# A change to a kernel

A Trainium2 kernel in Tile. Each change is traced through the code before it is run; then its result is given, and at the end why.

## The inputs

From the reference program:

~~~python
D_MODEL = 1024
BATCH = 1
SEQ = 512
DEPTH = 2
N_EVEN = (DEPTH + 1) // 2
N_ODD = DEPTH // 2
D_A = D_MODEL // 2
A_CONV = 3
D_B = D_MODEL // 2
POOL_WINDOWS = (2, 4, 8, 16)
POOL_GROUPS = len(POOL_WINDOWS)
POOL_GC = D_B // POOL_GROUPS
EV_IN = 3 * D_A + D_B
EV_MIX = D_A + D_B
D_C = D_MODEL // 2
HEAD_DIM = 64
H_C = D_C // HEAD_DIM
Q_BLOCK = 128
D_D = D_MODEL // 2
D_CONV = 31
OD_IN = 3 * D_C + H_C + 2 * D_D
OD_MIX = D_C + D_D
D_FF = int(math.ceil((8 * D_MODEL / 3) / 256) * 256)
ALPHA = (2.0 * DEPTH) ** 0.25
BETA = (8.0 * DEPTH) ** -0.25
LN_EPS = 1e-5
kernel_name = "hybrid_shortconv_pool_fox_conformer_deepnorm"
_drawn_inputs = setup_inputs
def setup_inputs(seed: int = 0) -> dict:
    key = jax.random.key(seed)
    ks = jax.random.split(key, 24)
    f32 = jnp.float32
    nrm = lambda k, shape, s: jax.random.normal(k, shape, f32) * s
    x = jax.random.normal(ks[0], (BATCH, SEQ, D_MODEL), f32)
    ev_w_in = nrm(ks[1], (N_EVEN, D_MODEL, EV_IN), D_MODEL ** -0.5)
    ev_conv_w = nrm(ks[2], (N_EVEN, A_CONV, D_A), A_CONV ** -0.5)
    ev_pool_w = nrm(ks[3], (N_EVEN, POOL_GROUPS, POOL_GC, POOL_GC), POOL_GC ** -0.5)
    ev_pool_scale = 1.0 + nrm(ks[4], (N_EVEN, D_B), 0.1)
    ev_w_out = nrm(ks[5], (N_EVEN, EV_MIX, D_MODEL), EV_MIX ** -0.5 * BETA)
    col_scale = jnp.ones((OD_IN,), f32).at[2 * D_C:3 * D_C].set(BETA)
    od_w_in = nrm(ks[6], (N_ODD, D_MODEL, OD_IN), D_MODEL ** -0.5) * col_scale
    od_forget_b = jax.random.uniform(ks[7], (N_ODD, H_C), f32, 1.0, 4.0)
    od_dw_w = nrm(ks[8], (N_ODD, D_CONV, D_D), D_CONV ** -0.5)
    od_dw_b = nrm(ks[9], (N_ODD, D_D), 0.02)
    od_cn_g = 1.0 + nrm(ks[10], (N_ODD, D_D), 0.05)
    od_cn_b = nrm(ks[11], (N_ODD, D_D), 0.02)
    od_w_out = nrm(ks[12], (N_ODD, OD_MIX, D_MODEL), OD_MIX ** -0.5 * BETA)
    ln_mix_g = 1.0 + nrm(ks[13], (DEPTH, D_MODEL), 0.05)
    ln_mix_b = nrm(ks[14], (DEPTH, D_MODEL), 0.02)
    ln_ffn_g = 1.0 + nrm(ks[15], (DEPTH, D_MODEL), 0.05)
    ln_ffn_b = nrm(ks[16], (DEPTH, D_MODEL), 0.02)
    ffn_w_in = nrm(ks[17], (DEPTH, D_MODEL, 2 * D_FF), D_MODEL ** -0.5)
    ffn_w_out = nrm(ks[18], (DEPTH, D_FF, D_MODEL), D_FF ** -0.5 * BETA)
    return {"x": x, "ev_w_in": ev_w_in, "ev_conv_w": ev_conv_w, "ev_pool_w": ev_pool_w,
            "ev_pool_scale": ev_pool_scale, "ev_w_out": ev_w_out, "od_w_in": od_w_in,
            "od_forget_b": od_forget_b, "od_dw_w": od_dw_w, "od_dw_b": od_dw_b,
            "od_cn_g": od_cn_g, "od_cn_b": od_cn_b, "od_w_out": od_w_out,
            "ln_mix_g": ln_mix_g, "ln_mix_b": ln_mix_b, "ln_ffn_g": ln_ffn_g,
            "ln_ffn_b": ln_ffn_b, "ffn_w_in": ffn_w_in, "ffn_w_out": ffn_w_out}
def setup_inputs(seed=0):
    import zlib
    import numpy as np
    out = dict(_drawn_inputs(seed))
    spreads = {}
    factors = {'od_forget_b': 176.4, 'od_dw_b': 8.0, 'od_cn_g': 5.919, 'od_cn_b': 22.564}
    for name, (base, spread) in spreads.items():
        noise = np.random.default_rng([zlib.crc32(name.encode()), seed]).standard_normal(out[name].shape)
        drawn = base * np.exp(spread * noise) if base else spread * noise
        out[name] = __import__('jax').numpy.asarray(drawn.astype(out[name].dtype))
    for name, factor in factors.items():
        out[name] = (out[name] * factor).astype(out[name].dtype)
    return out
~~~

## The kernel

This version passes the check below. Parts that the changes do not touch are left out, as marked.

~~~python
import itertools
import math
from contextlib import ExitStack
import concourse.bass as bass
import concourse.tile as tile
from concourse import mybir
from concourse.masks import make_identity
from concourse._compat import with_exitstack
F32 = mybir.dt.float32
F32R = mybir.dt.float32r
BF16 = mybir.dt.bfloat16
AF = mybir.ActivationFunctionType
ALU = mybir.AluOpType
PSUM = bass.MemoryType.PSUM
P = 128
S = 512
NT = S // P
D = 1024
KD = D // P
DFF = 2816
NF = DFF // P
DH = 512
HD = 64
NH = 8
KCONV = 31
ALPHA = 4.0 ** 0.25
EPS = 1e-5
NEG = -1e30
WPAD = 104
CP = 900
WARM = 6
START = "x0 x1 w0G x2 x3 w1G"
SPLIT = [(0, 256), (256, 512)]
FIRST = 2
PLAIN = 4
PART = 12
SHIFT = 16
DFIRST = 2
DG = 1
XA = 2
XG = (3, 8)
FPOS = 3
GT = (0, 31, 0, 4)
PRE = "C Q0 A0 Q1 V00 V01 A1 V10 V11"
SEQ = "S0 F0 T0 S1 S2 F1 F2 W T1 F3"
CS = [(4, 0), (4, 6), (5, 0), (5, 6)]
CW = [(6, 1), (6, 3), (6, 7), (6, 9)]
ZV = "VVAA"
LAST = "-- 00 01 10 11 20 21 --"
PIECES = [(896, 1024), (0, 512), (512, 896)]
@with_exitstack
def trunk(ctx, tc, x, ev_w_in, ev_conv_w, ev_pool_w, ev_pool_scale, ev_w_out, od_w_in,
          od_forget_b, od_dw_w, od_dw_b, od_cn_g, od_cn_b, od_w_out,
          ln_mix_g, ln_mix_b, ln_ffn_g, ln_ffn_b, ffn_w_in, ffn_w_out, out):
    nc = tc.nc
    pool = lambda name, bufs=1, **kw: ctx.enter_context(tc.tile_pool(name=name, bufs=bufs, **kw))
    const = pool("const")
    res = pool("res")
    rawp = pool("raw", 3)
    wtp = pool("wt", 8)
    wk = pool("wk", 2)
    banks = pool("banks", 1, space=PSUM)
    BANKS = dict(fl=2, sc=2, py=1, cv=1, tp=2)
    turn = itertools.cycle(("fl", "fl", "sc", "sc", "py", "cv"))
    def psum(tag=None):
        tag = tag or next(turn)
        return banks.tile([P, 512], F32, tag=tag, name=tag, bufs=BANKS[tag])
    def tpsum():
        return psum("tp")
    f32 = lambda ap: ap.bitcast(F32)
    def split(hi, lo, src, eng=None):
        nc.scalar.activation(hi, src, AF.Copy)
        (eng or nc.vector).tensor_tensor(lo, src, f32(hi), op=ALU.subtract)
    def mm3(acc, lh, ll, rh, rl, start, stop):
        nc.tensor.matmul(acc, lh, rh, start=start, stop=False)
        nc.tensor.matmul(acc, lh, rl, start=False, stop=False)
        nc.tensor.matmul(acc, ll, rh, start=False, stop=stop)
    def load_split(src, shape, eng=None, where=None):
        where = where or [dict(pool_=wtp, tag="wt", bufs=8)] * 2
        raw = rawp.tile([P] + shape, F32, tag="raw", name="raw")
        nc.sync.dma_start(raw, src)
        hi, lo = (w["pool_"].tile(w.get("shape", [P] + shape), F32R, tag=w["tag"], name="w", bufs=w["bufs"])
                  for w in where)
        if "shape" in where[0]:
            hi, lo = (w[:, :1024].rearrange("p (a b) -> p a b", b=shape[1]) for w in (hi, lo))
        split(hi, lo, raw, eng)
        return hi, lo
    def load_cols(w, c0, **kw):
        return load_split(w[:, c0:c0 + P].rearrange("(k p) c -> p k c", p=P), [KD, P], **kw)
    def load_rows(w, kp, c0, **kw):
        return load_split(w[kp * 256:(kp + 1) * 256, c0:c0 + 512].rearrange("(k p) c -> p k c", p=P),
                          [2, 512], **kw)
    wk.tile([P, WPAD], F32, tag="pad", name="wpad", bufs=1)
    xs = [res.tile([P, D], F32, tag=f"x{t}", name=f"x{t}") for t in range(NT)]
    xh = res.tile([P, KD, S], F32R, tag="xh", name="xh")
    xl = res.tile([P, KD, S], F32R, tag="xl", name="xl")
    ident = const.tile([P, P], F32, tag="ident", name="ident")
    make_identity(nc, ident)
    warm = const.tile([P, 2], F32, tag="warm", name="warm")
    nc.vector.memset(warm, 0.0)
    nc.scalar.activation(warm[:, 1:2], warm[:, 0:1], AF.Copy)
    warmup = psum("cv")
    for _ in range(WARM):
        nc.tensor.matmul(warmup[:, :P], ident, ident, start=True, stop=True)
    def transpose_x(t, gbt=None, tags=("tp", "tp")):
        for half in range(2):
            tp = psum(tags[half])
            for j in range(4):
                k = half * 4 + j
                nc.tensor.transpose(tp[:, j * P:(j + 1) * P], xs[t][:, k * P:(k + 1) * P], ident)
            src = tp
            if gbt is not None:
                src = wk.tile([P, S], F32, tag="sg", name="xt")
                for j in range(4):
                    k = half * 4 + j
                    blk = slice(j * P, (j + 1) * P)
                    if j < XA:
                        nc.scalar.activation(src[:, blk], tp[:, blk], AF.Identity,
                                             scale=gbt[:, 0, k:k + 1], bias=gbt[:, 1, k:k + 1])
                    else:
                        nc.vector.tensor_scalar(src[:, blk], tp[:, blk], gbt[:, 0, k:k + 1], gbt[:, 1, k:k + 1],
                                                op0=ALU.mult, op1=ALU.add)
            dst = (slice(None), slice(half * 4, half * 4 + 4), slice(t * P, (t + 1) * P))
            split(xh[dst], xl[dst], src.rearrange("p (j q) -> p j q", q=P))
    def project(accs, ws, ranges):
        for a, b in ranges:
            for acc, (wh, wl) in zip(accs, ws):
                for k in range(KD):
                    mm3(acc[:, a:b], wh[:, k, :], wl[:, k, :], xh[:, k, a:b], xl[:, k, a:b],
                        k == 0, k == KD - 1)
    ALL = [(0, S)]
    EDGE = [(0, 3 * P), (3 * P, S)]
    neghalf = const.tile([P, 1], F32, tag="neghalf", name="neghalf")
    nc.gpsimd.memset(neghalf, -0.5)
    def rstd_of(mv):
        rs = wk.tile([P, 2], F32, tag="rs", name="rs", bufs=4)
        nc.vector.tensor_scalar(rs[:, 0:1], mv[:, 1:2], EPS, None, op0=ALU.add)
        nc.gpsimd.tensor_tensor(rs[:, 1:2], rs[:, 0:1], neghalf, op=ALU.pow)
        return rs[:, 1:2]
    def residual(t, cols, acc, st, alpha=ALPHA):
        xc = xs[t][:, cols]
        if alpha == 1.0:
            nc.vector.tensor_tensor(xc, xc, acc, op=ALU.add)
        else:
            nc.vector.scalar_tensor_tensor(xc, xc, alpha, acc, op0=ALU.mult, op1=ALU.add)
        if st is not None:
            nc.vector.bn_stats(st, xc)
    lnt = const.tile([P, 3, 2, KD], F32, tag="lnt", name="lnt")
    def ln_params():
        rows = wk.tile([6 * KD, S], F32, tag="sg", name="rows")[:, :P]
        for i, (g, b) in enumerate(((ln_mix_g[0], ln_mix_b[0]), (ln_ffn_g[0], ln_ffn_b[0]),
                                    (ln_mix_g[1], ln_mix_b[1]))):
            for n, v in enumerate((g, b)):
                nc.sync.dma_start(rows[(2 * i + n) * KD:(2 * i + n + 1) * KD, :], v.rearrange("(k p) -> k p", p=P))
        tp = tpsum()
        nc.tensor.transpose(tp[:, :6 * KD], rows, ident[:6 * KD, :6 * KD])
        nc.vector.tensor_copy(lnt, tp[:, :6 * KD].rearrange("p (i n k) -> p i n k", i=3, n=2))
    def affine_steps(g, b, eng):
        gb = [wtp.tile([P, D], F32, tag="wt", name="gb") for _ in range(2)]
        for dst, v in zip(gb, (g, b)):
            nc.sync.dma_start(dst, v.partition_broadcast(P))
        return [lambda t=t, cs=slice(c * 512, (c + 1) * 512), v=v, op=op:
                eng.tensor_tensor(xs[t][:, cs], xs[t][:, cs], v[:, cs], op=op)
                for t in range(NT) for c in range(2) for v, op in zip(gb, (ALU.mult, ALU.add))]
    def late_affine(g, b, eng):
        steps = affine_steps(g, b, eng)
        with tc.high_priority(offset=-CP):
            for step in steps:
                step()
    def norm(t, st, gb, ln):
        mv = wk.tile([P, 2], F32, tag="mv", name="mv", bufs=4)
        nc.vector.bn_aggr(mv, st)
        rs = rstd_of(mv)
        if ln < 3:
            for c in range(2):
                xc = xs[t][:, c * 512:(c + 1) * 512]
                nc.vector.tensor_scalar(xc, xc, mv[:, 0:1], rs, op0=ALU.subtract, op1=ALU.mult)
            transpose_x(t, lnt[:, ln])
            return
        rows = slice(t * P, (t + 1) * P)
        for a, b in PIECES:
            xc, g, b_ = xs[t][:, a:b], gb[0][:, a:b], gb[1][:, a:b]
            if b == D:
                nb = wk.tile([P, 1], F32, tag="nb", name="nb")
                nc.vector.tensor_scalar(nb, mv[:, 0:1], rs, -1.0, op0=ALU.mult, op1=ALU.mult)
                nc.scalar.activation(xc, xc, AF.Identity, scale=rs, bias=nb)
                nc.gpsimd.tensor_tensor(xc, xc, g, op=ALU.mult)
                nc.gpsimd.tensor_tensor(xc, xc, b_, op=ALU.add)
                nc.scalar.dma_start(out[0, rows, a:b], xc)
            else:
                nc.vector.scalar_tensor_tensor(xc, xc, mv[:, 0:1], g, op0=ALU.subtract, op1=ALU.mult)
                nc.vector.scalar_tensor_tensor(xc, xc, rs, b_, op0=ALU.mult, op1=ALU.add)
                nc.sync.dma_start(out[0, rows, a:b], xc)
    class OutProj:
        def __init__(self, w, order, lhs, resident, resident_pool=lambda kp: None, eng=None, alpha=ALPHA):
            self.w, self.order, self.lhs, self.resident = w, order, lhs, resident
            self.resident_pool, self.eng, self.alpha = resident_pool, eng, alpha
            self.sts = [wk.tile([P, 3, 6], F32, tag="st", name="st", bufs=5) for _ in range(NT)]
            self.accs = {}
            self.ws = {}
        def load(self, kp, c, where=None):
            return load_rows(self.w, kp, c, eng=self.eng, where=where)
        def step(self, t, i, ws, part=None):
            q = slice(t * P, (t + 1) * P)
            for acc, cols in self.accs[t] if part is None else [self.accs[t][part]]:
                for kk in range(2):
                    lh, ll = self.lhs(2 * self.order[i] + kk)
                    mm3(acc, lh[:, q], ll[:, q], ws[0][:, kk, cols], ws[1][:, kk, cols],
                        i == 0 and kk == 0, i == len(self.order) - 1 and kk == 1)
        def first(self, i, tokens=range(NT)):
            if i not in self.ws:
                self.ws[i] = self.load(self.order[i], 0)
            for t in tokens:
                if i == 0:
                    self.accs[t] = [(psum("fl" if t < 2 else "sc"), slice(0, 512))]
                self.step(t, i, self.ws[i])
            if NT - 1 in tokens:
                del self.ws[i]
        def second(self, gb, ln):
            KP, order = len(self.order), self.order
            for t in range(NT):
                residual(t, slice(0, 512), self.accs[t][0][0], None if ln is None else self.sts[t][:, 0, :],
                         self.alpha)
                self.accs[t] = None
            tags = [["py"], ["cv"], ["fl"], ["fl", "sc"] if ln == 3 else ["fl"]]
            self.accs = [[(psum(tag)[:, :512 // len(ts)], slice(c * 256, c * 256 + 512 // len(ts)))
                          for c, tag in enumerate(ts)] for ts in tags]
            streamed = KP - self.resident
            for i in range(streamed):
                ws = self.load(order[i], 512)
                for t in range(NT):
                    self.step(t, i, ws)
            if ln is None:
                for t in range(NT):
                    residual(t, slice(512, D), self.accs[t][0][0], None, self.alpha)
# ... lines 236 to 245 left out
    def out_proj(gb, ln, *args, **kw):
        o = OutProj(*args, **kw)
        for i in range(len(o.order)):
            o.first(i)
        o.second(gb, ln)
    class Strassen:
        def __init__(self, hp):
            self.hp, self.z = hp, itertools.cycle(("py", "cv"))
        def block(self, kh, th):
            ks, ts = slice(4 * kh, 4 * kh + 4), slice(256 * th, 256 * th + 256)
            return xh[:, ks, ts], xl[:, ks, ts]
        def moving(self):
            V = nc.vector
            B = {(i, j): self.block(i, j) for i in range(2) for j in range(2)}
            new = lambda: rawp.tile([P, 4, 256], F32, tag="raw", name="comb")
            def less(eng, out, a, b):
                t = wtp.tile([P, 4, 256], F32, tag="wt", name="combl")
                eng.tensor_tensor(out, f32(a[0]), f32(b[0]), op=ALU.subtract)
                eng.tensor_tensor(t, f32(a[1]), f32(b[1]), op=ALU.subtract)
                eng.tensor_tensor(out, out, t, op=ALU.add)
            def minus(out, a, b):
                V.scalar_tensor_tensor(out, a, -1.0, f32(b[0]), op0=ALU.mult, op1=ALU.subtract)
                V.tensor_tensor(out, out, f32(b[1]), op=ALU.subtract)
            tile2 = lambda: [self.hp.tile([P, 4, 256], F32R, tag="T", name="T", bufs=6) for _ in range(2)]
# ... lines 270 to 274 left out
            minus(t2, t1, B[1, 1])
            split(*T2, t2)
            split(*T3, t3)
            split(*B[0, 1], t1)
            t4, T4 = new(), tile2()
            minus(t4, t2, B[1, 0])
            split(*T4, t4)
            self.B = dict(P1=B[0, 0], P2=B[1, 0], P3=B[1, 1], P4=T4, P5=B[0, 1], P6=T2, P7=T3)
        def split(self, raw):
            pair = [self.hp.tile([P, 4 * 256], F32R, tag="sw", name="sw", bufs=6).rearrange(
                "p (k c) -> p k c", c=256) for _ in range(2)]
            split(*pair, raw)
            return pair
        def load(self, w, n, out):
            raw = {}
            for key, row, c0 in (("11", 0, n * P), ("21", 0, DFF + n * P), ("22", 512, DFF + n * P),
                                 ("12", 512, n * P)):
                raw[key] = wtp.tile([P, 4, 256], F32, tag="wt", name="q" + key)
                nc.sync.dma_start(raw[key], w[row:row + 512, c0:c0 + 256].rearrange("(k p) c -> p k c", p=P))
            return dict(raw=raw, A={}, out=out)
        def add(self, g, name, a, b):
            raw = g["raw"]
            raw[name] = rawp.tile([P, 4, 256], F32, tag="raw", name="sum")
            nc.vector.tensor_tensor(raw[name], raw[a], raw[b], op=ALU.add)
        LEFT = dict(P1="11", P2="12", P3="S4", P4="22", P5="S1", P6="S2", P7="S3")
        def hi(self, g, name):
            g["A"][name] = [self.hp.tile([P, 4 * 256], F32R, tag="sw", name="sw", bufs=6).rearrange(
                "p (k c) -> p k c", c=256) for _ in range(2)]
            nc.scalar.activation(g["A"][name][0], g["raw"][self.LEFT[name]], AF.Copy)
        def lo(self, g, name):
            hi, lo = g["A"][name]
            nc.vector.tensor_tensor(lo, g["raw"][self.LEFT[name]], f32(hi), op=ALU.subtract)
        def product(self, g, name, bank, start=False, stop=False):
            (ah, al), (bh, bl) = g["A"][name], self.B[name]
            for i in range(2):
                acc, cols = bank[:, i * 256:(i + 1) * 256], slice(i * P, (i + 1) * P)
                for k in range(4):
                    for m, (l, r) in enumerate(((ah, bh), (ah, bl), (al, bh))):
                        nc.tensor.matmul(acc, l[:, k, cols], r[:, k, :], start=start and i == k == m == 0,
                                         stop=stop and i == 1 and k == 3 and m == 2, skip_group_check=True)
        halves = staticmethod(lambda t, j: t.rearrange("p (i s) -> p i s", i=2)[:, :, 256 * j:256 * (j + 1)])
        whole = staticmethod(lambda t: t.rearrange("p (i s) -> p i s", i=2))
        def copy(self, g, name, tag):
            g[name] = wk.tile([P, 512], F32, tag=tag, name=name)
            nc.scalar.activation(g[name], g["x"], AF.Copy)
        def gate(self, g, j):
            if j == 0:
                g["h"] = self.hp.tile([P, 2 * S], F32, tag="g", name="g", bufs=2)
            acc, part = (g["y"], g["u2"]) if j else (g["z"], g["c1"])
            nc.vector.tensor_tensor(self.halves(g["h"], j), self.whole(acc), self.whole(part), op=ALU.add)
        def silu(self, g, j):
            nc.scalar.activation(self.halves(g["h"], j), self.halves(g["h"], j), AF.Silu)
        def times(self, g, j):
            h = self.halves(g["h"], j)
            nc.vector.scalar_tensor_tensor(h, self.whole(g["u3"] if j else g["x"]), -1.0, h, op0=ALU.mult, op1=ALU.mult)
        def final(self, g, which):
            h, (hh, hl) = self.whole(g["h"]), g["out"]
            if which == "hi":
                nc.scalar.activation(hh, h, AF.Copy)
            else:
                nc.vector.tensor_tensor(hl, h, f32(hh), op=ALU.subtract)
        def opening(self, g):
            self.hi(g, "P1")
            self.add(g, "S1", "21", "22")
            self.lo(g, "P1")
        def group(self, g, last, load_next, then):
            V = nc.vector
            def if_last(f):
                if last:
                    f()
# ... lines 345 to 351 left out
            if_last(lambda: self.product(last, "P4", last["x"], stop=True))
            self.add(g, "S2", "S1", "11")
            if_last(lambda: self.hi(last, "P3"))
            if_last(lambda: self.lo(last, "P3"))
# ... lines 356 to 370 left out
            self.silu(g, 0)
            self.add(g, "S4", "S2", "12")
            g["y"] = psum("sc")
            self.product(g, "P5", g["y"], start=True)
            self.copy(g, "u2", "sg")
            if_last(lambda: self.silu(last, 1))
            if following:
                self.opening(following)
            else:
                then(0)
            if_last(lambda: self.times(last, 1))
# ... lines 382 to 389 left out
        def closing(self, last):
            V = nc.vector
# ... lines 392 to 403 left out
    def ffn(l):
        w_in, w_out = ffn_w_in[l], ffn_w_out[l]
        with tc.tile_pool(name=f"ffn{l}", bufs=1) as hp:
            pairs = []
            def new_pair():
                pairs.append([hp.tile([P, 2, S], F32R, tag="h", name=nm, bufs=PART) for nm in ("hh", "hl")])
                return pairs[-1]
            lhs = lambda k: [y[:, k % 2, :] for y in pairs[k // 2]]
            for n in range(PLAIN):
# ... lines 413 to 416 left out
                elif n >= FIRST:
                    accs = [psum(), psum()]
                    project(accs, [load_cols(w_in, n * P), load_cols(w_in, DFF + n * P)], ALL)
                pg, pu = accs[2 * n:2 * n + 2] if n < FIRST else accs
                if n % 2 == 0:
                    new_pair()
                sg = wk.tile([P, S], F32, tag="sg", name="sg")
                nc.scalar.activation(sg, pg, AF.Silu)
                h = wk.tile([P, S], F32, tag="h", name="h")
                nc.vector.tensor_tensor(h, pu, sg, op=ALU.mult)
                split(pairs[-1][0][:, n % 2, :], pairs[-1][1][:, n % 2, :], h)
            st = Strassen(hp)
            st.moving()
            hp.tile([P, SHIFT], F32, tag="shift", name="shift")
            def groups(ns, then=lambda i: None):
                ns, last = list(ns), None
                load = lambda: st.load(w_in, ns.pop(0), new_pair()) if ns else None
                g = load()
                st.opening(g)
                while g:
                    g, last = st.group(g, last, load, then), g
                st.closing(last)
            FIXED = {mybir.EngineType.PE, mybir.EngineType.Activation, mybir.EngineType.DVE}
            with tc.manual_schedule(engines=FIXED):
                o = OutProj(w_out, list(range(PART // 2)), lhs, 0)
                def load_out(i):
                    if i < PART // 2:
                        o.ws[i] = o.load(i, 0)
# ... lines 445 to 455 left out
            if l:
                g_, b_ = (hp.tile([P, 4 * 256], F32, tag="sw", name="gb", bufs=6) for _ in range(2))
# ... lines 458 to 463 left out
    par = const.tile([P, 4, 38], F32, tag="par", name="par")
    def params():
        rows = wk.tile([38, DH], F32, tag="sg", name="rows")
        nc.scalar.dma_start(rows[0:3, :], ev_conv_w[0])
        nc.scalar.dma_start(rows[3:4, :], ev_pool_scale)
        nc.scalar.dma_start(rows[4:35, :], od_dw_w[0])
        nc.scalar.dma_start(rows[35:36, :], od_dw_b)
        nc.scalar.dma_start(rows[36:37, :], od_cn_g)
        nc.scalar.dma_start(rows[37:38, :], od_cn_b)
        tp = tpsum()
        for j in range(4):
            nc.tensor.transpose(tp[:, j * 38:(j + 1) * 38], rows[:, j * P:(j + 1) * P], ident[:38, :38])
        nc.vector.tensor_copy(par, tp[:, :152].rearrange("p (j r) -> p j r", r=38))
    def even_mixer():
        w_in = ev_w_in[0]
        inv = const.tile([P, 16], F32, tag="inv", name="inv")
# ... lines 480 to 482 left out
        with tc.tile_pool(name="even", bufs=1) as ep:
            ys = [[ep.tile([P, 2, S], F32R, tag="y", name="y", bufs=8) for _ in range(2)] for _ in range(4)]
            HALF = [(0, 2 * P), (2 * P, S)]
            pw = []
            def pool_params():
                pwr = rawp.tile([P, 4, P], F32, tag="raw", name="pwr")
                nc.sync.dma_start(pwr, ev_pool_w[0].rearrange("g c d -> c g d"))
                pwh = ep.tile([P, 4, P], F32R, tag="pwh", name="pwh")
                pwl = ep.tile([P, 4, P], F32R, tag="pwl", name="pwl")
                split(pwh, pwl, pwr)
                return pwh, pwl
            def pool_in(pu, g):
                win = 2 ** (g + 1)
                u = ep.tile([P, S + P], F32, tag="u", name="u", bufs=2)
# ... lines 497 to 500 left out
                for i in range(g + 1):
                    n = ep.tile([P, S + P], F32, tag="sum", name="sum", bufs=3)[:, :S + 8]
# ... lines 503 to 505 left out
                y = wk.tile([P, S], F32, tag="h", name="pool")
# ... lines 507 to 509 left out
                zh = ep.tile([P, S], F32R, tag="zh", name="zh", bufs=2)
                zl = ep.tile([P, S], F32R, tag="zl", name="zl", bufs=2)
                split(zh, zl, y)
                return zh, zl
            def pool_out(g, zh, zl):
                py = psum()
                mm3(py, pw[0][:, g, :], pw[1][:, g, :], zh, zl, True, True)
                yh = ys[2 + g // 2][0][:, g % 2, :]
                nc.scalar.activation(yh, py, AF.Copy, scale=par[:, g, 3:4])
                nc.vector.scalar_tensor_tensor(ys[2 + g // 2][1][:, g % 2, :], py, par[:, g, 3:4], f32(yh),
                                               op0=ALU.mult, op1=ALU.subtract)
            ws = []
            for item in START.split():
                i = int(item[1])
                if item[0] == "x":
                    nc.sync.dma_start(xs[i], x[0, i * P:(i + 1) * P, :])
                    transpose_x(i, tags=(("tp", "tp"), ("sc", "sc"), ("py", "cv"), ("tp", "tp"))[i])
                else:
                    ws.append(load_cols(w_in, 3 * DH + i * P, eng=nc.gpsimd if item[2] == "G" else None))
            pus = [psum("fl"), psum("fl")]
            project(pus, ws, HALF)
# ... lines 531 to 540 left out
            for j in range(4):
# ... lines 542 to 546 left out
                cs = wk.tile([P, S], F32, tag="sg", name="cs")
                nc.scalar.activation(cs, pc, AF.Copy)
                cv = ep.tile([P, S + P], F32, tag="cv", name="cv", bufs=2)[:, :S + 2]
                nc.gpsimd.memset(cv[:, 0:2], 0.0)
                nc.vector.tensor_tensor(cv[:, 2:], pv, cs, op=ALU.mult)
                y = wk.tile([P, S], F32, tag="h", name="y")
# ... lines 553 to 556 left out
                nc.vector.tensor_tensor(y, pb, y, op=ALU.mult)
                split(ys[j // 2][0][:, j % 2, :], ys[j // 2][1][:, j % 2, :], y)
            out_proj(None, 0, ev_w_out[0], [2, 3, 0, 1], lambda k: [y[:, k % 2, :] for y in ys[k // 2]], 4,
                     lambda kp: [dict(pool_=ep, tag="wres", bufs=8)] * 2)
    def odd_mixer():
        w_in = od_w_in[0]
        FC = 3 * DH
        DC = 3 * DH + NH
        V = nc.vector
        G = nc.gpsimd
        with tc.tile_pool(name="odd", bufs=1) as op:
            identb = op.tile([P, P], BF16, tag="identb", name="identb")
            nc.gpsimd.tensor_copy(identb, ident)
            mask = op.tile([P, P], BF16, tag="mask", name="mask")
# ... lines 571 to 573 left out
            yc = [op.tile([P, 2, 2, S], F32R, tag="yc", name="yc", bufs=2) for _ in range(2)]
            convs = op.tile([P, 4, S], F32, tag="acc", name="convs")
            def conv(hp, j):
# ... lines 577 to 581 left out
                if n < KCONV:
                    prod = op.tile([P, 2, DH], F32, tag="np", name="prod", bufs=2)
                for i in range(n, KCONV):
# ... lines 585 to 587 left out
                    elif n == 0:
                        nc.scalar.activation(acc, hp[:, 0:S], AF.Identity, scale=tap(0), bias=par[:, j, 35:36])
                    else:
                        nc.scalar.activation(acc, hp[:, i:i + S], AF.Copy, scale=tap(i))
                for i in range(1, n):
                    V.scalar_tensor_tensor(acc if i == KCONV - 1 else part, hp[:, i:i + S], tap(i), part,
                                           op0=ALU.mult, op1=ALU.add)
                if 0 < n < KCONV:
                    V.tensor_tensor(acc, acc, part, op=ALU.add)
            lfh = op.tile([P, NT, NH], F32R, tag="lfh", name="lfh")
            lfl = op.tile([P, NT, NH], F32R, tag="lfl", name="lfl")
            small32 = op.tile([P, 64], F32, tag="small", name="small32")
            def forget_gates():
                fraw = rawp.tile([P, KD, P], F32, tag="raw", name="fraw")[:, :, :NH]
                nc.sync.dma_start(fraw, w_in[:, FC:FC + NH].rearrange("(k p) c -> p k c", p=P))
                fw = op.tile([P, KD, 2 * NH], F32R, tag="fw", name="fw")
                split(fw[:, :, 0:NH], fw[:, :, NH:], fraw)
                fb = small32[:, 32:64].rearrange("p (t h) -> p t h", h=NH)
                nc.sync.dma_start(fb, bass.AP(tensor=od_forget_b.tensor, offset=od_forget_b.offset,
# ... lines 607 to 613 left out
                fT = wk.tile([2 * NH, S], F32, tag="sg", name="fT")
# ... lines 615 to 621 left out
                small = wk.tile([P, S], F32, tag="h", name="gates")
# ... lines 623 to 640 left out
                V.scalar_tensor_tensor(lf, w, -2.0, zmin, op0=ALU.mult, op1=ALU.add)
                split(lfh, lfl, lf)
            for j in range(4):
                if j == 0:
                    ws = [load_cols(w_in, DC + i * DH + n * P, eng=G if n >= DG else None)
                          for n in range(DFIRST) for i in range(2)]
                    accs = [psum(tag) for _, tag in zip(ws, ("sc", "sc", "py", "fl"))]
                    project(accs, ws, SPLIT)
                elif j >= DFIRST:
                    ws = [load_cols(w_in, DC + i * DH + j * P, eng=G) for i in range(2)]
                    accs = [psum("fl" if j % 2 else "sc") for _ in range(2)]
                    project(accs, ws, ALL)
                pv, pg = accs[2 * j:2 * j + 2] if j < DFIRST else accs
                sg = wk.tile([P, S], F32, tag="sg", name="sg")
                nc.scalar.activation(sg, pg, AF.Sigmoid)
                hp = op.tile([P, S + KCONV - 1], F32, tag="hp", name="hp", bufs=4)
# ... lines 657 to 662 left out
            vs = [op.tile([P, NH, 2, HD], F32R, tag="v", name="v", bufs=4) for _ in range(NT)]
            wv, pvs = {}, {}
            def value_proj(half, u, ks=range(KD)):
# ... lines 666 to 678 left out
                if ks[-1] == KD - 1:
                    for i in range(2):
                        src = pvs[half, u][:, i * 256:(i + 1) * 256].rearrange("p (h c) -> p h c", c=HD)
                        hs = slice(4 * half, 4 * half + 4)
                        split(vs[2 * u + i][:, hs, 0, :], vs[2 * u + i][:, hs, 1, :], src)
            aug = op.tile([P, S], F32R, tag="aug", name="aug")
            def cumulate():
                trif = wk.tile([P, S], F32, tag="h", name="trif")
# ... lines 687 to 689 left out
                tri = wk.tile([P, S], F32R, tag="sg", name="tri")
# ... lines 691 to 693 left out
                terms.append(terms.pop(1))
                for i, (l, t) in enumerate(terms):
                    nc.tensor.matmul(pcum[:NH, t * P:], l[:, t, :], tri[:, :S - t * P],
                                     start=i == 0, stop=i == len(terms) - 1)
                rows = [aug[32 * i:32 * i + NH, :] for i in range(4)]
                nc.scalar.activation(rows[0], pcum[:NH, :], AF.Copy)
                V.tensor_tensor(rows[1], pcum[:NH, :], f32(rows[0]), op=ALU.subtract)
                nc.scalar.activation(rows[2], pcum[:NH, :], AF.Copy, scale=-1.0)
                V.scalar_tensor_tensor(rows[3], pcum[:NH, :], -1.0, f32(rows[2]), op0=ALU.mult, op1=ALU.subtract)
            def load_qk(j):
                raws = []
                for c in (j * P, DH + j * P):
                    raw = rawp.tile([P, KD, P], F32, tag="raw", name="raw")
                    nc.sync.dma_start(raw, w_in[:, c:c + P].rearrange("(k p) c -> p k c", p=P))
                    raws.append(raw)
                out_ = []
                for i in range(2):
                    wh = wtp.tile([P, KD, 2, HD], F32R, tag="wt", name="wqh")
                    wl = wtp.tile([P, KD, 2, HD], F32R, tag="wt", name="wql")
                    for n, raw in enumerate(raws):
                        split(wh[:, :, n, :], wl[:, :, n, :], raw[:, :, i * HD:(i + 1) * HD], G)
                    out_.append((wh, wl))
                return out_
            wqk = {}
            pqk = {}
            def qk_proj(h, ks=range(KD)):
                if ks[0] == 0:
                    if h % 2 == 0:
                        wqk[h], wqk[h + 1] = load_qk(h // 2)
                    pqk[h] = psum("fl")
                wh, wl = wqk[h]
                for k in ks:
                    mm3(pqk[h], wh[:, k, :, :].rearrange("p a c -> p (a c)"),
                        wl[:, k, :, :].rearrange("p a c -> p (a c)"), xh[:, k, :], xl[:, k, :],
                        k == 0, k == KD - 1)
            lo, up = slice(0, HD), slice(HD, P)
            Ts = [op.tile([P, 4, S], F32R, tag=f"qk{i}", name=f"qk{i}") for i in range(3)]
            for T in Ts:
                nc.gpsimd.memset(f32(T[HD:HD + 4, 2:4, :]), 1.0)
            def operands(h):
                T = Ts[h % 3]
                pq = pqk[h]
                nc.scalar.activation(T[lo, 0, :], pq[lo, :], AF.Copy, scale=1.0 / 8.0)
                V.scalar_tensor_tensor(T[up, 0, :], pq[lo, :], 1.0 / 8.0, f32(T[lo, 0, :]),
                                       op0=ALU.mult, op1=ALU.subtract)
                nc.scalar.activation(T[lo, 1, :], pq[up, :], AF.Copy)
                V.tensor_tensor(T[lo, 3, :], pq[up, :], f32(T[lo, 1, :]), op=ALU.subtract)
                nc.sync.dma_start(f32(T[lo, 2, :]), f32(T[lo, 0, :]))
                nc.sync.dma_start(f32(T[up, 1, :]), f32(T[lo, 1, :]))
                return T
            def add_cum(h, T):
                for i in range(2):
                    nc.sync.dma_start(f32(T[HD + 2 * i:HD + 2 * i + 2, 2 + i, :]),
                                      f32(aug[64 * i + h:64 * i + h + 33:32, :]))
            OFF = [0, 512, 896, 1152]
            POFF = [0, 128, 384, 768]
            def softmax(h, T):
                pr = op.tile([P, 1280], F32, tag="pr", name="pr", bufs=2)
                def stage(bs):
                    bank, c, parts = psum("sc"), 0, []
                    for b in bs:
                        n = (b + 1) * P
                        q = slice(b * P, n)
                        sc = bank[:, c:c + n]
                        c += n
                        nc.tensor.matmul(sc, T[:, 0, q], T[:, 1, :n], start=True, stop=False)
                        nc.tensor.matmul(sc[:, q], identb, mask, start=False, stop=False)
                        nc.tensor.matmul(sc, T[:HD + 4, 2, q], T[:HD + 4, 3, :n], start=False, stop=True)
                        parts.append((b, n, sc))
                    for b, n, sc in parts:
                        nm = wk.tile([P, 2], F32, tag="nm", name="nm", bufs=4)
                        sm = wk.tile([P, 2], F32, tag="sm", name="sm", bufs=4)
                        V.tensor_reduce(nm[:, 0:1], sc, axis=mybir.AxisListType.X, op=ALU.max, negate=True)
                        pb = pr[:, POFF[b]:POFF[b] + n]
                        nc.scalar.activation(pb, sc, AF.Exp, bias=nm[:, 0:1], accum_out=sm[:, 0:1])
                        V.reciprocal(sm[:, 1:2], sm[:, 0:1])
                        nc.scalar.activation(pb, pb, AF.Copy, scale=sm[:, 1:2])
                return pr, [lambda bs=bs: stage(bs) for bs in ((3,), (2, 0), (1,))]
            def transpose_p(pr):
                th = op.tile([P, 1280], F32R, tag="th", name="th", bufs=1)
                tl = op.tile([P, 1280], F32R, tag="tl", name="tl", bufs=1)
                def stage(kbs):
                    for kb in kbs:
                        n = S - kb * P
                        tp = tpsum()
                        for b in range(kb, NT):
                            nc.tensor.transpose(tp[:, (b - kb) * P:(b - kb + 1) * P],
                                                pr[:, POFF[b] + kb * P:POFF[b] + (kb + 1) * P], ident)
                        split(th[:, OFF[kb]:OFF[kb] + n], tl[:, OFF[kb]:OFF[kb] + n], tp[:, :n])
                return th, tl, lambda: stage((0, 1)), lambda: stage((2, 3))
            y32 = {}
            def weigh(h, th, tl):
                j, i = h // 2, h % 2
                if i == 0:
                    y32[j] = wk.tile([P, S], F32, tag="h", name="yatt")
                py = psum("py")
                terms = [(p, kb) for kb in range(NT) for p in (th, tl)]
                terms.append(terms.pop(1))
                for m, (p, kb) in enumerate(terms):
                    nc.tensor.matmul(py[:, kb * P:], vs[kb][:, h, :, :].rearrange("p a c -> p (a c)"),
                                     p[:, OFF[kb]:OFF[kb] + S - kb * P],
                                     start=m == 0, stop=m == len(terms) - 1)
                tmp = wk.tile([HD, S], F32, tag="sg", name="tmp")
                nc.scalar.activation(tmp, py[up, :], AF.Copy)
                V.tensor_tensor(y32[j][i * HD:(i + 1) * HD, :], py[lo, :], tmp, op=ALU.add)
                if i == 1:
                    split(yc[j // 2][:, j % 2, 0, :], yc[j // 2][:, j % 2, 1, :], y32[j], G if j < 3 else V)
            yds = []
            ns = []
            def conv_stats(t):
                if t % 2 == 0:
                    ns.append(op.tile([P, 2, DH], F32, tag="np", name="npair", bufs=2))
                tp = psum("cv")
                for j in range(4):
                    nc.tensor.transpose(tp[:, j * P:(j + 1) * P], convs[:, j, t * P:(t + 1) * P], ident)
                st = wk.tile([P, 6], F32, tag="cst", name="cst")
                mv = wk.tile([P, 2], F32, tag="mv", name="mv", bufs=4)
                V.bn_stats(st, tp)
                V.bn_aggr(mv, st)
                rs = rstd_of(mv)
                V.tensor_scalar(ns[-1][:, t % 2, :], tp, mv[:, 0:1], rs, op0=ALU.subtract, op1=ALU.mult)
            halfgb = small32[:, :8].rearrange("p (j r) -> p j r", r=2)
            V.tensor_scalar(halfgb, par[:, :, 36:38], 0.5, None, op0=ALU.mult)
            def conv_swish(j):
                if j >= 2:
                    j_ = j - 2
                    yds.append((Ts[2][:, 2 * j_, :], Ts[2][:, 2 * j_ + 1, :]))
                else:
                    yds.append([op.tile([P, S + KCONV - 1], F32R, tag="hp", name="yd", bufs=4)[:, :S] for _ in range(2)])
                pt = psum("cv")
                for t in range(NT):
                    nc.tensor.transpose(pt[:, t * P:(t + 1) * P], ns[t // 2][:, t % 2, j * P:(j + 1) * P], ident)
                y = wk.tile([P, S], F32, tag="h", name="yconv")
                z = wk.tile([P, S], F32, tag="sg", name="zconv")
                nc.scalar.activation(y, pt, AF.Tanh, bias=halfgb[:, j, 1:2], scale=halfgb[:, j, 0:1])
                if ZV[j] == "V":
                    V.tensor_scalar(z, pt, halfgb[:, j, 0:1], halfgb[:, j, 1:2], op0=ALU.mult, op1=ALU.add)
                else:
                    nc.scalar.activation(z, pt, AF.Identity, bias=halfgb[:, j, 1:2], scale=halfgb[:, j, 0:1])
                V.scalar_tensor_tensor(y, y, 1.0, z, op0=ALU.add, op1=ALU.mult)
                split(*yds[j], y)
            def lhs(k):
                if k >= 4:
                    return yds[k - 4]
                return yc[k // 2][:, k % 2, 0, :], yc[k // 2][:, k % 2, 1, :]
            spare = iter([dict(pool_=op, tag="v", bufs=4, shape=[P, 1024])] * 4
                         + [dict(pool_=op, tag="pr", bufs=2, shape=[P, 1280])] * 2
                         + [dict(pool_=op, tag=tag, bufs=1, shape=[P, 1280]) for tag in ("th", "tl")])
            proj = OutProj(od_w_out[0], [0, 2, 3, 1], lhs, 4, lambda kp: [next(spare), next(spare)], eng=G)
            ctx2 = ctx.enter_context(ExitStack())
            T = {}
            A, B = (0, 1), (2, 3)
            def new_head(h):
                T[h] = operands(h)
                add_cum(h, T[h])
            for op_ in PRE.split():
                if op_[0] == "V":
                    value_proj(int(op_[1]), int(op_[2]))
                elif op_ == "C":
                    cumulate()
                elif op_[0] == "Q":
                    qk_proj(int(op_[1]))
                    T[int(op_[1])] = operands(int(op_[1]))
                else:
                    add_cum(int(op_[1]), T[int(op_[1])])
            def qk(h):
                def part(i):
                    qk_proj(h, range(2 * i, 2 * i + 2))
                    if i == 3:
                        new_head(h)
                return [lambda i=i: part(i) for i in range(4)]
            done = {i: [] for i in range(3)}
            def part_of(token):
                if token == "--":
                    return lambda: None
                i, t = int(token[0]), int(token[1])
                done[i].append(t)
                return lambda: proj.first(i, (t,))
            parts = [part_of(token) for token in LAST.split()]
            fill = [qk(h) for h in range(2, NH)] + [parts[:4], parts[4:]]
            extra = {}
            for t in range(NT):
                extra.setdefault(CS[t], []).append(lambda t=t: conv_stats(t))
            for j in range(4):
                extra.setdefault(CW[j], []).append(lambda j=j: conv_swish(j))
            extra.setdefault(XG, []).append(lambda: late_affine(ln_ffn_g[0], ln_ffn_b[0], G))
            run = lambda key: [f() for f in extra.get(key, ())]
            ctx2.enter_context(tc.manual_schedule(engines={mybir.EngineType.PE}))
            pt, seq = {}, SEQ.split()
            for h in range(NH):
                probs, stages = softmax(h, T[h])
                for i, op_ in enumerate(seq):
                    g = h if i > seq.index("W") else h - 1
                    if op_[0] == "S":
                        stages[int(op_[1])]()
                    elif op_[0] == "F":
                        fill[h][int(op_[1])]()
                    elif g >= 0 and op_ == "W":
                        weigh(g, *pt[g][:2])
                    elif g >= 0 and op_[0] == "T":
                        if g not in pt:
                            pt[g] = transpose_p(last if g < h else probs)
                        pt[g][2 + int(op_[1])]()
                    run((h, i))
                last = probs
            run((NH, 0))
            tail = [op_ for op_ in ("T0", "T1") if seq.index(op_) < seq.index("W")]
            if NH - 1 not in pt:
                pt[NH - 1] = transpose_p(last)
            for t, op_ in zip(B, (tail + [None, None])[:2]):
                proj.first(0, (t,))
                if op_:
                    pt[NH - 1][2 + int(op_[1])]()
            weigh(NH - 1, *pt[NH - 1][:2])
            for i in range(1, 3):
                proj.first(i, [t for t in range(NT) if t not in done[i]])
            for g in (A, B):
                proj.first(3, g)
            ctx2.close()
            proj.second(None, 2)
    even_mixer()
    ffn(0)
    odd_mixer()
    ffn(1)
_INS = ["x", "ev_w_in", "ev_conv_w", "ev_pool_w", "ev_pool_scale", "ev_w_out", "od_w_in", "od_forget_b",
        "od_dw_w", "od_dw_b", "od_cn_g", "od_cn_b", "od_w_out", "ln_mix_g", "ln_mix_b", "ln_ffn_g",
        "ln_ffn_b", "ffn_w_in", "ffn_w_out"]
def kernel(**inputs):
    import numpy as np
    import concourse.bacc as bacc
    from concourse.bass_utils import run_bass_kernel_spmd
    nc = bacc.Bacc("TRN2", target_bir_lowering=False, num_devices=1)
    arrays, args = {}, []
    for name in _INS:
        a = np.ascontiguousarray(inputs[name])
        arrays[f"in_{name}"] = a
        args.append(nc.dram_tensor(f"in_{name}", a.shape, mybir.dt.from_np(a.dtype), kind="ExternalInput").ap())
    args.append(nc.dram_tensor("out_y", (1, S, D), F32, kind="ExternalOutput").ap())
    with tile.TileContext(nc, schedule_with_timeline_sim=True) as tc:
        trunk(tc, *args)
    r = run_bass_kernel_spmd(nc, [arrays], core_ids=[0])
    return r.results[0]["out_y"]
~~~

## The check

Each version is built for the chip and then run in the instruction-level simulator with its race detector on. The run must end, and the outputs must be finite and agree with the reference within bounds. A version can fail by a data race, a semaphore race, a deadlock, NaN or inf, wrong values, a read of memory that it has not written, or a refusal by the build. The simulator fills memory that was never written with NaN and refuses most reads of bytes that still belong to an earlier tile. Tile gives a tile its slot at its first write; tiles of one tag take their slots in the order in which the code first writes them, while other ready work may be reordered; a deadlock over slots is found when the kernel is built. The race detector takes semaphore waits and drains, with what follows from them, as order. Queue order serves between TensorE's matmuls and transposes, except in the row-tile case below; on another engine it does not order a compute instruction's write after an earlier compute instruction's read, whatever the distance. It also counts as data races, when nothing orders them, two engines on one PSUM bank and 32-partition quadrant, reads included; two matmuls from different row tiles of one tiling mode into one bank and quadrant; and two Pool instructions in which different Q7 cores both read or both write the same 16 partitions, the cores being counted from each operand's start partition. A wait on an engine's compute instruction covers its earlier compute instructions. Most reads of SBUF or PSUM bytes last written under another tensor's name are refused, padding included.

## Change 1, to the kernel above

~~~diff
--- before.py
+++ after.py
@@ -42,6 +42,7 @@
 FPOS = 3
 GT = (0, 31, 0, 4)
 PRE = "C Q0 A0 Q1 V00 V01 A1 V10 V11"
+SEQ0 = "F0 F1 S0 S1 S2 F2 F3"
 SEQ = "S0 F0 T0 S1 S2 F1 F2 W T1 F3"
 CS = [(4, 0), (4, 6), (5, 0), (5, 6)]
 CW = [(6, 1), (6, 3), (6, 7), (6, 9)]
@@ -882,7 +883,7 @@
             pt, seq = {}, SEQ.split()
             for h in range(NH):
                 probs, stages = softmax(h, T[h])
-                for i, op_ in enumerate(seq):
+                for i, op_ in enumerate(seq if h else SEQ0.split()):
                     g = h if i > seq.index("W") else h - 1
                     if op_[0] == "S":
                         stages[int(op_[1])]()
~~~

### Trace

1. The diff, hunk by hunk.
 - Hunk 1 adds the string `SEQ0 = "F0 F1 S0 S1 S2 F2 F3"`. It has seven tokens, four F and three S, with no T and no W.
 - Hunk 2 changes the loop to `for i, op_ in enumerate(seq if h else SEQ0.split()):`. Head 0 walks SEQ0 and heads 1 to 7 walk SEQ. It touches TensorE issue order for head 0, PSUM tags fl, sc and tp, tiles th, tl, pr and qk, and the index pairs (0, i).

2. Old trip h = 0. `seq` is S0 F0 T0 S1 S2 F1 F2 W T1 F3, so `seq.index("W")` is 7.
 - At i = 2 (T0) and i = 7 (W), `g = h if i > seq.index("W") else h - 1` gives -1, so both are skipped.
 - At i = 8 (T1), g is 0. `pt[0] = transpose_p(probs)` is made, and `pt[g][2 + int(op_[1])]()` calls entry 3, `lambda: stage((2, 3))`.
 - So the old head 0 did carry one transposing step.

3. New trip h = 0.
 - i = 0 and 1 run fill[0][0] and fill[0][1], i = 2 to 4 run the three softmax stages, and i = 5 and 6 run fill[0][2] and fill[0][3].
 - i never exceeds 6, and no token begins with T. `pt` is still empty when `last = probs` runs.

4. Do the moved fills have their operands?
 - fill[0] is `qk(2)`. Its part 0 takes `load_qk(1)` because 2 % 2 is 0, and sets `pqk[2] = psum("fl")`. The loads do not depend on any softmax stage.
 - Part 3 calls `new_head(2)`, which writes `Ts[2]` before h = 2 reads T[2].
 - The four parts stay in order 0, 1, 2, 3, so `k == 0` still starts the group and `k == KD - 1` still stops it.
 - This suspicion is closed by `return [lambda i=i: part(i) for i in range(4)]`.

5. Can the three softmax stages in a row lock on bank tag sc?
 - sc has two slots. The third `psum("sc")` waits for the readers of the first: the max reduction and the Exp for b = 3.
 - Those run on VectorE and ScalarE and need only the first bank and the `nm` column. No later TensorE instruction feeds them.
 - In between, fl holds pqk[2]; of the banks before it, pqk[0] and pqk[1] were read by `operands` in PRE, and those of `value_proj` by `split`. No cycle appears here.

6. Are any `extra` entries lost with the shorter loop? The keys are (4,0), (4,6), (5,0), (5,6), (6,1), (6,3), (6,7), (6,9) and `XG = (3, 8)`. None has h = 0, so `run((0, i))` had nothing to call.

7. Who now runs stage (2, 3) for head 0? Trip h = 1 walks SEQ.
 - i = 2, T0: 2 is not above 7, so g = 0. `if g not in pt` is true, and `transpose_p(last if g < h else probs)` takes head 0's pr. Entry 2, `stage((0, 1))`, runs.
 - i = 7, W: g = 0, so `weigh(0, th, tl)` runs.
 - i = 8, T1: g = 1. A new th and tl are made for head 1, and its stage (2, 3) runs.
 - Entry 3 of pt[0] is therefore never called by any trip. The tail after the loop handles only `NH - 1`.

8. Which bytes does that leave?
 - stage((0, 1)) writes `th[:, OFF[kb]:OFF[kb] + n]`: kb = 0 covers 0 to 512 and kb = 1 covers 512 to 896. The same holds for tl.
 - `weigh` forms eight terms, kb 0 to 3 for th and tl, and reads `p[:, OFF[kb]:OFF[kb] + S - kb * P]`. kb = 2 reads columns 896 to 1152 and kb = 3 reads 1152 to 1280.
 - So columns 896 to 1280 of both tiles are read with no writer.

9. Could an earlier tile of the same name have filled them? Tags th and tl have `bufs=1`, and `transpose_p` is first called here, for head 0. The other th and tl users are the `spare` entries, loaded later by the output projection. No earlier write under this name exists.
 - The odd pool opens after the ffn0 pool has closed, so these columns hold either an earlier pool's bytes or the NaN fill. Both make the read a fault on first use.

10. Later heads, a middle trip h = 4: T0 and W serve g = 3, whose T1 ran in h = 3. For h = 7, T1 builds pt[7], and the tail runs T0 from `tail`. Only head 0 is short of a stage.

11. Weighing. The forecast is a failure at `weigh(0, ...)` in trip h = 1, on the kb = 2 and kb = 3 matmuls. They read th and tl columns 896 to 1280 that nothing wrote. This follows from the printed loop on every schedule, since no instruction that writes those columns is issued before the read. NaN in the output would be only its consequence, so the read itself ranks first. The left-out lines do not bear on it.

Verdict before the run: it reads memory that it has not written, or goes out of bounds (chance of passing: 2 in 100).

### Result

The version read memory that it had not written, or went out of bounds.

~~~text
RuntimeError: Attempt to read data for sbuf tensor th_5707 (id: 645) accessed memory that's potentially conflicting with
  - g_4036 (line 323, id: 488)
~~~

## Trying a fix

Steps 7 to 9 found this fault. Tensor th_5707 is head 0's th, read in columns 896 to 1280 before `stage((2, 3))` writes them; g_4036, from line 323, is the gate tile left there by ffn0. The repair must restore head 0's T1 at an index above 7, after its softmax stages.

~~~diff
--- before.py
+++ after.py
@@ -43,5 +43,5 @@
 GT = (0, 31, 0, 4)
 PRE = "C Q0 A0 Q1 V00 V01 A1 V10 V11"
-SEQ0 = "F0 F1 S0 S1 S2 F2 F3"
+SEQ0 = "F0 F1 S0 S1 S2 F2 F3 W T1"
 SEQ = "S0 F0 T0 S1 S2 F1 F2 W T1 F3"
 CS = [(4, 0), (4, 6), (5, 0), (5, 6)]
~~~

At index 7 the W gives g = -1 and is skipped; at index 8 T1 gives g = 0, so stage (2, 3) fills columns 896 to 1280 from head 0's finished probs, and T0 in trip 1 fills the rest. Tags th and tl keep the same first writes, and tp frees through `split`. The remaining risk is a slot lock from the fills placed ahead of the scores, but their loads and `operands` need nothing from head 0's softmax. Chance of passing: 93 in 100.

The patched version passed the check.

The pass confirms that the restored stage removes the unwritten read; the patched version was not run on a chip. It cures the fault and keeps all seven tokens of the change in order, giving up only a head 0 trip free of transposes. "must restore head 0's T1 at an index above 7" is too strong: a call of `pt[0][3]()` between T0 and W would serve. "before `stage((2, 3))` writes them" misleads: no such write followed for head 0.

## Why change 1 failed

The deciding rule is that, for most reads, every column a tile's consumer reads must first be written under that tile's name. It follows from the code, the stated check and the message. Before the change, T1 in trip h = 0 gave head 0 its last two key blocks before `weigh(0, ...)` read all four. By the code, a chip would multiply stale bytes into head 0's output; not run.

The trace in hindsight. Step 7 decided it, and step 8 turned it into columns; a recount of OFF (896 + 256 = 1152, 1152 + 128 = 1280) agrees. The result settles step 9's doubt between an earlier pool's bytes and the NaN fill: they were an earlier tile's. Step 5 on slots of tags fl and sc is partly open: `value_proj`, partly left out, also runs in PRE, so that step does not rest wholly on printed lines. The patched version keeps the three softmax stages in a row and F0 and F1 ahead of them, and it passes, so that order caused no slot deadlock there.

To carry over. When a token schedule for one trip of a software-pipelined loop is replaced, list each stage that trip also starts for its own item, and check that every column the later consumer reads still has a writer.
